# A change to a kernel

A Trainium2 kernel in raw Bass. Each change is traced through the code before it is run; then its result is given, and at the end why.

## The inputs

From the reference program:

~~~python
D_MODEL = 1024
BATCH = 1
SEQ = 512
DEPTH = 1
HEAD_DIM = 64
A_Q_HEADS = 8
A_KV_HEADS = 2
A_WINDOW = 128
B_GROUPS = ((128, 1), (512, 4), (2048, 16))
B_HEADS_PER_GROUP = 8
A_WIDTH = A_Q_HEADS * HEAD_DIM
B_WIDTH = B_HEADS_PER_GROUP * HEAD_DIM
N_BRANCHES = 2
N_BUCKETS = 32
MAX_DISTANCE = 1024
REL_HEADS = A_Q_HEADS + len(B_GROUPS) * B_HEADS_PER_GROUP
PROJ_SIZES = (A_WIDTH, A_KV_HEADS * HEAD_DIM, A_KV_HEADS * HEAD_DIM,
              len(B_GROUPS) * B_WIDTH, len(B_GROUPS) * B_WIDTH, len(B_GROUPS) * B_WIDTH,
              A_WIDTH, B_WIDTH, N_BRANCHES * D_MODEL)
IN_WIDTH = sum(PROJ_SIZES)
EPS = 1e-6
NEG_INF = -1e30
DEPTH_2 = 2
D_MIX = D_MODEL
A_HEADS = 4
A_WIDTH_2 = A_HEADS * HEAD_DIM
A_CHUNK = 128
B_HEADS = 8
B_DK = 64
B_DV = 64
B_WIDTH_2 = B_HEADS * B_DV
B_CONV = 4
B_CHUNK = 64
C_HEADS = 4
C_DK = 32
C_DV = 64
C_KEY = C_HEADS * C_DK
C_WIDTH = C_HEADS * C_DV
C_RANK = 16
C_TAU = 16.0
C_CHUNK = 64
D_FF = 2816
EPS_2 = 1e-5
def setup_inputs(seed=0):
    out = dict(first_inputs(seed))
    for name, value in second_inputs(seed + 1).items():
        if name != "x":
            out[name + "_2"] = value
    return out
def setup_inputs(seed=0):
    import zlib
    import numpy as np
    out = dict(_drawn_inputs(seed))
    spreads = {}
    factors = {'norm_gain': 8.0,
     'q_norm_a': 8.0,
     'k_norm_a': 8.0,
     'q_norm_b': 8.0,
     'k_norm_b': 8.0,
     'sink_a': 8.0,
     'b_merge': 8.0,
     'sgu_ln_g_2': 8.0,
     'sgu_ln_b_2': 58.326,
     'sgu_b_2': 3.52,
     'gdn_norm_g_2': 2.719,
     'gla_gate_up_2': 3.661,
     'gla_gate_b_2': 8.0,
     'gla_norm_g_2': 5.053}
    for name, (base, spread) in spreads.items():
        noise = np.random.default_rng([zlib.crc32(name.encode()), seed]).standard_normal(out[name].shape)
        drawn = base * np.exp(spread * noise) if base else spread * noise
        out[name] = jnp.asarray(drawn.astype(out[name].dtype))
    for name, factor in factors.items():
        out[name] = (out[name] * factor).astype(out[name].dtype)
    return out
~~~

## The kernel

This version passes the check below. Parts that the changes do not touch are left out, as marked.

~~~python
from contextlib import ExitStack
import numpy as np
import concourse.bass as bass
from concourse import mybir
F32 = mybir.dt.float32
F32R = mybir.dt.float32r
ALU = mybir.AluOpType
ACT = mybir.ActivationFunctionType
AXX = mybir.AxisListType.X
P = 128
TOK = 512
D = 1024
KT = D // P
DFF = 2816
FT = DFF // P
LAYERS = 2
ALPHA = (2.0 * LAYERS) ** 0.25
EPS2 = 1e-5
EPS_L2 = 1e-6
CH = 64
NCH = TOK // CH
PAIRS = 4
UP = 2 * FT // 2
DOWN = 2 * KT
INP = 14
OUTP = KT // 2
PER = 2 * UP + 2 * DOWN + INP + OUTP
OFF_UP1, OFF_DN1 = 0, UP
OFF_IN = UP + DOWN
OFF_OUT = OFF_IN + INP
# ... lines 31 to 33 left out
VIEW = (1, 1, 4, 4)
HALF = (128, 64, 64, 64)
WIDE = (True, True, False, False)
ORDER = (0, 2, 1, 3)
VW = (128, 256, 256, 256)
PROJ = 22
GATE0 = PROJ
MERGE0 = GATE0 + 4
BASE = MERGE0 + 12 + 4
TILES = 2 * MERGE0
UNITS = 128
def tile_kind(j):
    c, t = divmod(j, 2)
    if c >= PROJ:
        return "z", j - 2 * PROJ
    if c < 4:
        return (("q", 0), ("k", 0), ("v", 0), ("v", 0), ("q", 1), ("q", 2), ("k", 2), ("q", 3))[j]
    d, r = divmod(c - 4, 3)
    p = 4 + 2 * d + (r == 2)
    return ("v" if r == 1 else "qk"[t], p)
def q_slot(n):
    return n % 4
def k_slot(n):
    return n // 2 if n < 4 else (n + 2) % 4
def v_col(n):
    return 0 if n < 4 else 256 * ((n // 2 + 1) % 2)
QK = [j for j in range(2 * PROJ) if tile_kind(j)[0] in "qk"]
def normed_by(n):
    return 1 + max(m for m, j in enumerate(QK) if tile_kind(j) in (("q", n), ("k", n - n % 2 if n < 4 else n)))
def v_tile(n):
    return max(j for j in range(2 * PROJ) if tile_kind(j) == ("v", 0 if n < 4 else n - n % 2))
# ... lines 65 to 80 left out
SHARE, LAST = slots()
ROOT_AT = [LAST[QK[2 * i + 1]] + 3 if i else -3 for i in range(len(QK) // 2)]
MEAN_AT = [LAST[j] + 2 if m >= 2 else -4 for m, j in enumerate(QK)]
P1_QN, P1_SINK, P1_BM = 8, 12, 16
def buckets(rel):
    half, exact, far = 16, 8, 1024
    n = np.abs(rel)
    nf = np.maximum(n, exact).astype(np.float32)
    large = exact + (np.log(nf / np.float32(exact)) / np.float32(np.log(far / exact)) * np.float32(half - exact)).astype(np.int32)
    return (rel > 0) * half + np.where(n < exact, n, np.minimum(large, half - 1))
def bias_constants():
    out = np.zeros((P, 2048), np.float32)
    r = np.arange(512)
    for t, (stride, mid) in enumerate(((1, 255), (4, 127))):
        out[buckets((r - mid) * stride), 512 * t + r] = 1
    for g, (mid, step) in enumerate(((255, 1), (255, 1), (127, 1), (127, 4))):
        near = ((r - mid) % step == 0) & (np.abs(r - mid) <= HALF[g] * step)
        row, c = 8 * (g % 2), 1024 + 512 * (g // 2)
        out[row:row + 8, c:c + 512] = np.where(near, 0.0, 1e30)
    return out
def const_columns():
    at, parts = {}, []
    n = 0
    def put(name, a):
        nonlocal n
        a = np.asarray(a, np.float32).reshape(P, -1)
        at[name] = (n, a.shape[1])
        parts.append(a)
        n += a.shape[1]
# ... lines 110 to 122 left out
    put("keep", np.tile((np.arange(TOK) % CH != 0)[None, :], (P, 1)))
# ... lines 124 to 134 left out
CONST_AT, CONSTS = const_columns()
NC = CONSTS.shape[1]
PK_LN, PK_CONV, PK_GN, PK_LAN, PK_ALOG, PK_DT, PK_GB, PK_UP = 0, 48, 96, 97, 98, 99, 100, 104
NPK = 232
SG_G, SG_B, SG_BS, SG_W = 0, 256, 512, 768
NSG = 1280
LV_DVE = 4 * 8 + 4
PAIR_DVE = 13
SIGNALS = {
# ... lines 144 to 221 left out
    "qk_normed": "a tile of q or k is normed in its place",
# ... lines 223 to 269 left out
def program(nc, stream, pk, sg, consts, bias_consts, rel, p1, x_in, out):
    with ExitStack() as ctx:
        bias_dram_t = nc.dram_tensor("bias_rows", (4, 8, 512), F32)
        bias_dram = bias_dram_t.ap()
        def sem(name):
            return ctx.enter_context(nc.semaphore(name))
        def sb(name, kb, shape, dt=F32):
            return nc.alloc_sbuf_tensor_at(name, shape, dt, offset=OFS + int(kb * K1))
        OFS = (nc.sbuf_base + 31) // 32 * 32
# ... lines 279 to 300 left out
        LT = sb("LT", 144, [P, PAIRS, NCH, CH])
        Tm = sb("Tm", 152, [P, PAIRS, NCH, CH])
        TT = sb("TT", 160, [P, PAIRS, NCH, CH])
# ... lines 304 to 334 left out
        ps = nc.alloc_psum_tensor("ps", [P, 8, TOK], F32)
# ... lines 336 to 340 left out
        qg = sb("qg", 96, [P, 4, TOK])
        kg = sb("kg", 104, [P, 4, TOK])
# ... lines 343 to 368 left out
        def C(name):
            a, w = CONST_AT[name]
            return const[:, a:a + w]
        sel = C("sel").rearrange("p (a b) -> p a b", a=PAIRS)
        seln = C("seln").rearrange("p (a b) -> p a b", a=2)
        def bc(v, n=NCH):
            return v.unsqueeze(1).to_broadcast([P, n, v.shape[1]])
        def col(v):
            return v.unsqueeze(2).to_broadcast([P, v.shape[1], CH])
        def chunks(v):
            return v.rearrange("p (c t) -> p c t", t=CH)
# ... lines 380 to 384 left out
        BASE_E = (BASE - MERGE0) // 2
        E0_PER = (OFF_DN1 + OFF_DN2 - OFF_IN) // 2
        N_CHUNKS = BASE + LAYERS * PER + 2
        def n_evac(l, p, off):
            n = (min(off, OFF_DN1) + (max(off - OFF_IN, 0) if off <= OFF_DN2 else OFF_DN2 - OFF_IN)) // 2
            if p:
                n += max(min(off, OFF_IN) - OFF_DN1, 0) // 2 + max(off - OFF_DN2, 0) // 2
            return l * (E0_PER + p * 2 * KT) + BASE_E + n
        def c_no(l, off):
            return l * PER + BASE + off
        def eps_col(name):
            k = ("eps_ln", "eps2", "eps_l2").index(name)
            return cols[:, k:k + 1]
        IN_ROWS, IN_CQK, IN_CV, IN_AU, IN_AV, IN_CR, IN_Z = range(6, 13)
        def in_products_pe(l, pe, chunk_t, chunk_n, ready):
            te = nc.tensor
            for j in range(INP):
# ... lines 402 to 408 left out
                if j == IN_CQK:
                    pe.wait_ge(evac[0], n_evac(l, 0, OFF_IN) + IN_ROWS // 2 + 1)
                    te.matmul(ps[:, 4, :], params[64:80, PK_UP:PK_UP + P], rows[64:80, :], start=True, stop=True).then_inc(s["gla_logits"], 1)
                if j == IN_Z:
                    pe.wait_ge(s["spatial_pool"], l * 3 + 3)
# ... lines 414 to 474 left out
        def conv_silu(l, act, q):
            act.wait_ge(evac[q % 2], n_evac(l, q % 2, OFF_IN) + q // 2 + 1)
            nc.scalar.activation(qkv[:, 2 * q:2 * q + 2, :], qkv[:, 2 * q:2 * q + 2, :], ACT.Silu).then_inc(s["conv_silu"], 1)
# ... lines 478 to 536 left out
        def decayed_qk(l, dve):
            ve = nc.vector
            a0 = l * 16
            dve.wait_ge(s["gla_gate_act"], l * 7 + 5)
            ve.scalar_tensor_tensor(out=cqk[:, 0, :], in0=cqk[:, 0, :], scalar=32.0 ** -0.5, in1=tmp[:, 0, :], op0=ALU.mult, op1=ALU.mult).then_inc(s["gla_dve"], 1)
            ve.tensor_tensor(tmp[:, 1, :], tmp[:, 1, :], cqk[:, 1, :], ALU.mult).then_inc(s["gla_dve"], 1)
            dve.wait_ge(s["gla_gate_act"], l * 7 + 7)
            dve.wait_ge(s["gla_dve"], a0 + 6)
            ve.tensor_tensor(cqk[:, 1, :], cqk[:, 1, :], tmp[:, 2, :], ALU.mult).then_inc(s["gla_dve"], 1)
# ... lines 546 to 560 left out
        def norm_squares(act, tiles, n0, first=False, t0=0):
            for t, tile in enumerate(tiles):
                if not first:
                    act.wait_ge(s["head_ms"], n0 + t - 1)
                nc.scalar.activation(tmp[:, (t0 + t) % 2, :], tile, ACT.Square).then_inc(s["head_square"], 1)
        def norm_roots(act, tiles, n0, scale, eps, first=False, t0=0):
            for t in range(tiles):
                act.wait_ge(s["head_ms"], n0 + t + 1)
                if not first:
                    act.wait_ge(s["head_rstd"], n0 + t - 1)
                nc.scalar.activation(tmp[:, 2 + (t0 + t) % 2, :], ps[:, 6 + (t0 + t) % 2, :], ACT.Sqrt, scale=scale, bias=eps).then_inc(s["head_std"], 1)
        def heads_norm_act(act, tiles, n0, scale, eps):
            for t in range(len(tiles) + 1):
                if t < len(tiles):
                    norm_squares(act, tiles[t:t + 1], n0 + t, t0=t)
                if t:
                    norm_roots(act, 1, n0 + t - 1, scale, eps, t0=t - 1)
        def heads_norm_pe(pe, n_tiles, n0, first=False):
            for t in range(n_tiles):
                n = n0 + t
                pe.wait_ge(s["head_square"], n + 1)
                if not first:
                    pe.wait_ge(s["head_std"], n - 1)
                nc.tensor.matmul(ps[:, 6 + t % 2, :], C("head_mean"), tmp[:, t % 2, :], start=True, stop=True).then_inc(s["head_ms"], 1)
        def heads_norm_dve(dve, tiles, factors, n0, then=None, first=False):
            for t in range(len(tiles)):
# ... lines 587 to 597 left out
        def qk_tiles():
            return [qkv[:, t, :] for t in range(8)]
        def o_tiles():
            return [oT[:, pr, :] for pr in range(PAIRS)]
        def oA_tiles():
            return [oA[:, a, :] for a in range(2)]
        def mixer_pe(l, pe):
# ... lines 605 to 629 left out
            for c in range(NCH):
                b, t = 64 * (c % 2), c // 2
                for h in range(4):
                    dst = ps[64 * (h % 2):64 * (h % 2) + 64, 2 * (h // 2) + c % 2, t * CH:(t + 1) * CH]
                    te.matmul(dst, stA[32 * h:32 * h + 32, c, :], cqk[32 * h:32 * h + 32, 0, c * CH:(c + 1) * CH], start=True, stop=False)
                    mm = te.matmul(dst, cv[b:b + 64, t, 64 * h:64 * h + 64], pA[b:b + 64, h, t, :], start=False, stop=True)
            mm.then_inc(s["gla_pe"], 1)
            heads_norm_pe(pe, 2, hn + 8)
            pe.wait_ge(s["head_std"], l * 14 + 10)
            pe.sem_inc(s["apart_pe"], 1)
            for src, b0 in ((kT, 0), (vT, 4)):
                for pr in range(PAIRS):
                    for c in range(NCH):
                        for b in (0, 64):
                            mm = te.matmul(ps[b:b + 64, b0 + pr, c * CH:(c + 1) * CH], src[b:b + 64, pr, c * CH:(c + 1) * CH],
                                           C("eye64")[b:b + 64, :], start=True, stop=True)
                mm.then_inc(s["by_token_ps"], 1)
            pe.wait_ge(s["by_token_sb"], l * 2 + 2)
            pe.wait_ge(s["gate_dve"], l * 4 + 4)
            pe.wait_ge(s["gate_act"], l * 5 + 5)
            for base_, bank in ((32, 4), (0, 5)):
                for c in range(NCH):
                    for b in range(2):
                        mm = te.matmul(ps[64 * b:64 * b + 64, bank, c * PAIRS:(c + 1) * PAIRS], decay_sum[base_:base_ + 8, c * CH:(c + 1) * CH],
                                       seln[base_:base_ + 8, b, :], start=True, stop=True)
            mm.then_inc(s["columns_ps"], 1)
            for pr in range(PAIRS):
# ... lines 657 to 659 left out
                if pr >= 2:
                    pe.wait_ge(s["pair_dve"], l * PAIR_DVE * PAIRS + (pr - 2) * PAIR_DVE + 12)
                te.matmul(ps[:, b4, :], sel[32:40, pr, :], decay_sum[32:40, :], start=True, stop=True)
                te.matmul(ps[:, b4 + 1, :], sel[0:8, pr, :], decay_sum[0:8, :], start=True, stop=True)
                for c in range(NCH):
                    for b in (0, 64):
                        te.matmul(ps[b:b + 64, b4 + 2, c * CH:(c + 1) * CH], kT[b:b + 64, pr, c * CH:(c + 1) * CH],
                                  kT[b:b + 64, pr, c * CH:(c + 1) * CH], start=True, stop=True)
                for c in range(NCH):
                    for b in (0, 64):
                        mm = te.matmul(ps[b:b + 64, b4 + 3, c * CH:(c + 1) * CH], kT[b:b + 64, pr, c * CH:(c + 1) * CH],
                                       qT[b:b + 64, pr, c * CH:(c + 1) * CH], start=True, stop=True)
                mm.then_inc(s["pair_ps"], 1)
            pe.wait_ge(s["pair_dve"], (l + 1) * PAIR_DVE * PAIRS)
            pe.sem_inc(s["apart_pe"], 1)
            def level(lev, last):
                for pr in range(PAIRS):
# ... lines 677 to 679 left out
                    for c in range(NCH):
                        for b in (0, 64):
                            mm = te.matmul(ps[b:b + 64, pr, c * CH:(c + 1) * CH], tmp[b:b + 64, pr, c * CH:(c + 1) * CH],
                                           Tm[b:b + 64, pr, c, :], start=True, stop=True)
                    mm.then_inc(s["level_x"], 1)
                for pr in range(PAIRS):
# ... lines 686 to 688 left out
                    for a, (lt, rt) in enumerate(((TT, Xb), (Xb, TT))):
                        if a or not last:
                            for c in range(NCH):
                                for b in (0, 64):
                                    mm = te.matmul(ps[b:b + 64, 4 + 2 * (pr % 2) + a, c * CH:(c + 1) * CH], lt[b:b + 64, pr, c, :],
                                                   rt[b:b + 64, pr, c, :], start=True, stop=True)
                    mm.then_inc(s["level_tx"], 1)
            with pe.Fori(0, 4) as lev:
                level(lev, False)
            level(4, True)
            pe.wait_ge(s["level_t"], l * LV_DVE + 8 + LV_DVE)
            pe.wait_ge(s["factor_dve"], l * 6 + 6)
            pe.sem_inc(s["apart_pe"], 1)
            for pr in range(PAIRS):
                for c in range(NCH):
                    for b in (0, 64):
                        mm = te.matmul(ps[b:b + 64, pr, c * CH:(c + 1) * CH], bk[b:b + 64, pr, c, :], TT[b:b + 64, pr, c, :], start=True, stop=True)
            mm.then_inc(s["wu_ps"], 1)
            for pr in range(PAIRS):
                for c in range(NCH):
                    for b in (0, 64):
                        mm = te.matmul(ps[b:b + 64, 4 + pr, c * CH:(c + 1) * CH], TT[b:b + 64, pr, c, :], vN[b:b + 64, pr, c, :], start=True, stop=True)
            mm.then_inc(s["wu_ps"], 1)
            pe.wait_ge(s["wu_sb"], l * 2 + 2)
            pe.sem_inc(s["apart_pe"], 1)
            HEADS = [(pr, b) for pr in range(PAIRS) for b in (0, 64)]
            for c in range(NCH):
# ... lines 716 to 718 left out
                for pr, b in HEADS:
                    mm = te.matmul(ps[b:b + 64, 0, pr * CH:(pr + 1) * CH], nwT[b:b + 64, pr, c, :], st[b:b + 64, pr, :], start=True, stop=True)
                mm.then_inc(s["rec_u"], 1)
                if c >= 2:
# ... lines 723 to 729 left out
                for pr, b in HEADS:
                    mm = te.matmul(ps[b:b + 64, 3, pr * CH:(pr + 1) * CH], kN[b:b + 64, pr, c, :], unew[b:b + 64, pr, :], start=True, stop=True)
                mm.then_inc(s["rec_increment"], 1)
                for dst, (pr, b) in zip(out_at, HEADS):
# ... lines 734 to 779 left out
        def mix_hi(l, act, tiles):
            for k, src, name, n in tiles:
                act.wait_ge(s[name], l * {"spatial_done": 2, "delta_done": 4, "gla_done": 2}[name] + n)
                nc.scalar.activation(xh[:, k, :], src, ACT.Copy).then_inc(s["mixed_hi"], 1)
        def mix_rest(l, pool, tiles, n0):
            for m, (k, src) in enumerate(tiles):
                pool.wait_ge(s["mixed_hi"], l * 8 + n0 + m + 1)
                nc.gpsimd.tensor_tensor(xl[:, k, :], src, xh[:, k, :].bitcast(F32), ALU.subtract).then_inc(s["mixed_lo"], 1)
# ... lines 788 to 816 left out
        def mixer_dve(l, dve):
# ... lines 818 to 840 left out
            def gate(a):
                ve.tensor_tensor(cr[:, a, :], cr[:, a, :], oA[:, a, :], ALU.mult).then_inc(s["gla_done"], 1)
# ... lines 843 to 855 left out
                def done(n):
                    dve.wait_ge(s["pair_dve"], d0 + n)
# ... lines 858 to 891 left out
            def by_token(v):
                return v[:, :, :].rearrange("p c a -> p a c").unsqueeze(3).to_broadcast([P, PAIRS, NCH, CH])
# ... lines 894 to 900 left out
            def level(lev, last):
                for pr in range(PAIRS):
                    dve.wait_ge(s["level_tx"], l * 20 + lev * 4 + pr + 5)
                    for a, M in enumerate((Tm, TT)):
                        if a or not last:
                            ve.tensor_tensor(M[:, pr], M[:, pr], chunks(ps[:, 4 + 2 * (pr % 2) + a, :]), ALU.subtract).then_inc(s["level_t"], 1)
            with dve.Fori(0, 4) as lev:
                level(lev, False)
            level(4, True)
            dve.wait_ge(s["wu_ps"], l * 2 + 2)
            ve.tensor_copy(u_own[:, :, :, :], ps[:, 4:8, :].rearrange("p a (c t) -> p a c t", t=CH)).then_inc(s["wu_sb"], 1)
# ... lines 912 to 926 left out
            def gate_z(pr):
                ve.tensor_tensor(oT[:, pr, :], oT[:, pr, :], zs[:, pr, :], ALU.mult).then_inc(s["delta_done"], 1)
            dve.wait_ge(s["rec_out_sb"], l * 8 + 8)
            heads_norm_dve(dve, o_tiles(), [params[:, PK_GN:PK_GN + 1]] * 4, hn + 10, gate_z)
        def view(v, r):
            return v.rearrange("p (l r) -> p r l", r=r)
        def own(v, r):
            return v.rearrange("p (r l) -> p r l", r=r)
        def tiled(v, r):
            return view(v, r) if r == 4 else v.rearrange("p (a l) -> p a l", l=P)
        def back(v):
            return v.rearrange("p (a l) -> p a l", l=P)[:, :, ::-1]
        def gate_tile(i):
            return zg[:, i, :] if i < 6 else zg_far[:, i - 6, :]
        def unit(u):
            n, h, i = u // 8, 2 * (u // 8 % 4) + u % 8 // 4, u % 4
            return n, ORDER[n // 4], h, i
        def key_tiles(g, i):
            return [j for j in (i - 1, i, i + 1) if 0 <= j < 4] if WIDE[g] else [i]
        def bias_of(g, h, i):
            if not WIDE[g]:
                return (bias_near, bias_far)[g == 3][:, h, :]
            a = P if i == 0 else 0
            return bias_wide[:, h, a:a + P * len(key_tiles(g, i))]
        def rest(pool, n, p):
            pool.wait_ge(s["chunk_hi"], n + 1)
            pool.wait_ge(s["chunk_lo"], n)
            nc.gpsimd.tensor_tensor(wl[:, p, :], raw[:, p, :], wh[:, p, :].bitcast(F32), ALU.subtract).then_inc(s["chunk_lo"], 1)
        def block1_pool(pool):
# ... lines 956 to 962 left out
            for o in range(2):
                pool.dma_start(bias_dram[2 * o:2 * o + 2].rearrange("g h r -> (g h) r"), bias_rows[0:16, o, :]).then_inc(s["bias_dram"], 16)
            pool.wait_ge(s["bias_dram"], 32)
            def toeplitz(g, dst, m):
                src = bass.AP(bias_dram_t, g * 8 * 512, [[1, P], [512, 8], [1, m]])
                return pool.dma_start(dst[:, :, 0:m], src)
# ... lines 969 to 971 left out
            for n in range(2, MERGE0 + 2):
                rest(pool, n, n % 2)
                if n == 8:
                    pool.wait_ge(s["att_logits"], 32)
                    toeplitz(1, bias_wide, 384).then_inc(s["bias_wide"], 16)
            for pr in range(PAIRS):
# ... lines 978 to 991 left out
        X_SLOT = (0, 1, 3, 5)
        def block1_act(act, round_chunk):
            ac = nc.scalar
            def first_chunk(p):
                act.wait_ge(landed[p], 16)
                ac.activation(wh[:, p, :], raw[:, p, :], ACT.Copy).then_inc(s["chunk_hi"], 1)
# ... lines 998 to 1002 left out
            first_chunk(0)
            act.wait_ge(s["ms_x"], KT)
            act.wait_ge(s["columns_set"], 4)
            ac.activation(bsq[:, 2, :], ps[:, 5, :], ACT.Sqrt, bias=eps_col("eps_l2")).then_inc(s["rms_x"], 1)
            first_chunk(1)
            for k in range(KT):
                act.wait_ge(s["h_tile"], k + 1)
                ac.activation(xh[:, k, :], h_new[:, k % 4, :], ACT.Copy).then_inc(s["h_tile_hi"], 1)
            def copy_out(j):
                c, t = divmod(j, 2)
                kind, a = tile_kind(j)
                act.wait_ge(s["chunk_used"] if t else s["tile_done"], c + 1)
                src = ps[:, j % 2, :]
                if kind == "v":
                    w, col = VW[ORDER[a // 4]], v_col(a)
                    ac.activation(vg[:, 2 * t:2 * t + 2, col:col + w], src[:, 0:2 * w].rearrange("p (a b) -> p a b", a=2), ACT.Copy).then_inc(s["tile_copied"], 1)
                elif kind == "z":
                    if a == 6:
                        act.wait_ge(s["qk_normed"], len(QK))
                    ac.activation(gate_tile(a), src, ACT.Copy).then_inc(s["tile_copied"], 1)
                else:
                    m, r = QK.index(j), VIEW[ORDER[a // 4]]
                    if m >= 2:
                        act.wait_ge(s["qk_ms"], m - 1)
                    if kind == "q":
                        ac.activation(back(bsq[:, m % 2, :]), tiled(src, r), ACT.Square).then_inc(s["qk_square"], 1)
                        ac.activation(back(qg[:, q_slot(a), :]), tiled(src, r), ACT.Copy).then_inc(s["tile_copied"], 1)
                    else:
                        ac.activation(own(bsq[:, m % 2, :], r), view(src, r), ACT.Square).then_inc(s["qk_square"], 1)
                        ac.activation(own(kg[:, k_slot(a), :], r), view(src, r), ACT.Copy).then_inc(s["tile_copied"], 1)
            def roots(i):
                for m in (2 * i, 2 * i + 1):
                    act.wait_ge(s["qk_ms"], m + 1)
                    if m >= 2:
                        act.wait_ge(s["qk_normed"], m - 1)
                    ac.activation(bsq[:, 2 + m % 2, :], ps[:, 2 + m % 2, :], ACT.Sqrt, bias=eps_col("eps_l2")).then_inc(s["qk_std"], 1)
            for u in range(-4, UNITS + 4):
                done = [j for j in range(TILES) if LAST[j] == u - 1]
                for j in done:
                    copy_out(j)
                if u in ROOT_AT:
                    roots(ROOT_AT.index(u))
                if 0 <= u < UNITS:
                    _, g, h, i = unit(u)
                    w = P * len(key_tiles(g, i))
                    c = i * 8 + h
                    act.wait_ge(s["att_logits"], u + 1)
                    if u >= 3:
                        act.wait_ge(s["att_probs_t"], u - 2)
                    ac.activation(probs[:, u % 3, 0:w], logits[:, u % 2, 0:w], ACT.Exp, scale=-1.0, bias=neg_max[:, g, c:c + 1],
                                  accum_out=prob_sum[:, g, c:c + 1]).then_inc(s["att_probs"], 1)
                if u >= 11 and u % 8 == 3:
                    if u == 11:
                        act.wait_ge(s["bias_dram"], 32)
                    out_pair(act, u // 8 - 1)
                for j in done:
                    if j % 2:
                        round_chunk(j // 2 + 2, j // 2 % 2)
            for g in range(4):
                act.wait_ge(s["stat_ps"], g + 1)
                ac.activation(tiled(stat_rows[0:8, g, :], VIEW[g]), back(ps[0:8, 2 + g, :]), ACT.Copy).then_inc(s["stat_max"], 1)
            act.wait_ge(s["tile_copied"], TILES)
            for i in range(3):
                ac.activation(zg[:, 2 * i:2 * i + 2, :], zg[:, 2 * i:2 * i + 2, :], ACT.Silu).then_inc(s["gate_silu"], 1)
            ac.activation(zg_far[:, :, :], zg_far[:, :, :], ACT.Silu).then_inc(s["gate_silu"], 1)
            act.wait_ge(s["stat_sum"], 4 + 5)
            ac.activation(stat_rows[0:8, 9:12, :], stat_rows[0:8, 9:12, :], ACT.Exp).then_inc(s["stat_exp"], 1)
            ac.activation(stat_rows[0:8, 8, :], stat_rows[0:8, 8, :], ACT.Exp).then_inc(s["stat_exp"], 1)
            ac.activation(shared[0:8, 0, :], shared[0:8, 0, :], ACT.Exp, bias=params1[0:8, P1_SINK:P1_SINK + 1]).then_inc(s["stat_exp"], 1)
            def y_parts(pr):
                for b in range(2):
                    act.wait_ge(s["y_gated"], 2 * pr + b + 1)
                    ac.activation(yh[:, 4 * b + pr, :], group_out[:, b, pr, :], ACT.Copy).then_inc(s["y_hi"], 1)
            n = MERGE0
            for f in range(4):
                for b in range(3):
                    p = n % 2
                    act.wait_ge(s["chunk_used"], n + 1)
                    if b < 2:
                        if f and b == 0:
                            act.wait_ge(s["merge_step"], 2 * f)
                        for t in range(2):
                            c = P1_BM + 8 * b + 2 * f + t
                            ac.activation(merge[:, b, t, :], ps[:, 2 * p + t, :], ACT.Sigmoid, bias=params1[:, c:c + 1]).then_inc(
                                *((s["merge_gate"], 1) if t == 0 else (evac[p], 1)))
                    round_chunk(n + 2, p)
                    if f == 0 and b < 2:
                        for pr in ((0,), (1, 2, 3))[b]:
                            y_parts(pr)
                    n += 1
                act.wait_ge(s["merge_step"], 2 * f + 2)
                ac.activation(merge_h[:, 2 * f:2 * f + 2, :], merge[:, 2, :, :], ACT.Copy).then_inc(s["merge_hi"], 1)
            for j in range(4):
                p = n % 2
                act.wait_ge(evac[p], (n - MERGE0) // 2 + 1)
                for t in range(2):
                    k = 2 * j + t
                    ac.activation(xh[:, k, :], x[:, k, :], ACT.Copy).then_inc(s["x1_hi"], 1)
                round_chunk(n + 2, p)
                n += 1
        def out_pair(act, n):
            g = ORDER[n // 4]
            act.wait_ge(s["att_values"], 8 * n + 8)
            nc.scalar.activation(tiled(group_out[:, g, n % 4, :], VIEW[g]), back(ps[:, 7, :]), ACT.Copy).then_inc(s["att_out"], 1)
        def block1_dve(dve, rest_chunk):
# ... lines 1108 to 1125 left out
            def rstd_of(m, c0, c1):
                dve.wait_ge(s["qk_std"], m + 1)
                ve.reciprocal(bsq[:, 2 + m % 2, c0:c1], bsq[:, 2 + m % 2, c0:c1]).then_inc(s["qk_rstd"], 1)
            def normed(m):
                kind, a = tile_kind(QK[m])
                first = a < 4
                dve.wait_ge(s["qk_rstd"], 2 * m + 2)
                dve.wait_ge(s["tile_copied"], QK[m] + 1)
                dst = qg[:, q_slot(a), :] if kind == "q" else kg[:, k_slot(a), :]
                if kind == "q":
                    f = cols[:, 3:4] if first else cols[:, 4:5]
                else:
                    f = params1[:, P1_QN + 1:P1_QN + 2] if first else params1[:, P1_QN + 3:P1_QN + 4]
                ve.scalar_tensor_tensor(out=dst, in0=dst, scalar=f, in1=bsq[:, 2 + m % 2, :], op0=ALU.mult, op1=ALU.mult).then_inc(s["qk_normed"], 1)
            for m in range(2):
                rstd_of(m, 0, 256)
                rstd_of(m, 256, 512)
                normed(m)
            for u in range(UNITS + 2):
                if u < UNITS:
                    _, g, h, i = unit(u)
                    w = P * len(key_tiles(g, i))
                    c = i * 8 + h
                    if u == 0:
# ... lines 1150 to 1154 left out
                    if u == 96:
                        dve.wait_ge(s["bias_far"], 16)
                    dve.wait_ge(s["att_scores"], u + 1)
                    if u >= 2:
                        dve.wait_ge(s["att_probs"], u - 1)
                    ve.tensor_tensor_reduce(out=logits[:, u % 2, 0:w], in0=ps[:, 4 + u % 2, 0:w], in1=bias_of(g, h, i), scale=1.0, scalar=3e38,
                                            op0=ALU.add, op1=ALU.min, accum_out=neg_max[:, g, c:c + 1]).then_inc(s["att_logits"], 1)
                if u >= 2:
                    v = u - 2
                    _, g, _, i = unit(v)
                    w = P * len(key_tiles(g, i))
                    dve.wait_ge(s["att_probs_t"], v + 1)
                    if v >= 2:
# ... lines 1168 to 1237 left out
        def block1_pe(pe):
# ... lines 1239 to 1246 left out
            for o in range(2):
                mm = te.matmul(ps[0:16, 4 + 2 * o, :], rel_table[0:32, 16 * o:16 * o + 16], bias_cst[0:32, 512 * o:512 * o + 512], start=True, stop=True)
            mm.then_inc(s["bias_ps"], 1)
            def begin(n):
                pe.wait_ge(s["chunk_lo"], n + 1)
                if n >= MERGE0 + 2:
                    pe.wait_ge(evac[n % 2], (n - MERGE0) // 2)
            def features(n, kk, rh, rl, dst, w0, width, block):
                p = n % 2
                steps = [(w, r, k) for k in range(kk) for w, r in ((wh, rh), (wh, rl), (wl, rh))]
                for m, (w, r, k) in enumerate(steps):
                    mm = te.matmul(dst, w[:, p, w0 + k * block:w0 + k * block + P], r(k), start=(m == 0), stop=(m == len(steps) - 1))
                return mm
            def h_first():
                pe.wait_ge(s["chunk_lo"], 1)
                for k in range(KT):
                    pe.wait_ge(s["h_tile_lo"], k + 1)
                    for t in range(2):
                        for a, (w, r) in enumerate(((wh, xh), (wh, xl), (wl, xh))):
                            mm = te.matmul(ps[:, t, :], w[:, 0, 256 * k + P * t:256 * k + P * t + P], r[:, k, :], start=(k == 0 and a == 0), stop=(k == KT - 1 and a == 2))
                        if k == KT - 1:
                            mm.then_inc(s["chunk_used"] if t else s["tile_done"], 1)
            def tokens(v, r, t):
                if r == 1:
                    return v[:, t * P:(t + 1) * P]
                return view(v, r)[:, t, :]
# ... lines 1273 to 1275 left out
                    p = c % 2
                    kind, a = tile_kind(j)
                    if t == 0:
                        pe.wait_ge(s["chunk_lo"], c + 1)
                    pe.wait_ge(s["tile_copied"], j - 1)
                    if j - 2 in QK:
                        pe.wait_ge(s["qk_square"], QK.index(j - 2) + 1)
                    if kind == "v":
                        w, r = VW[ORDER[a // 4]], VIEW[ORDER[a // 4]]
                        for tt in (2 * t, 2 * t + 1):
                            dst = ps[:, j % 2, w * (tt % 2):w * (tt % 2) + w]
                            for k in range(KT):
                                for m, (x_, w_) in enumerate(((xh, wh), (xl, wh), (xh, wl))):
                                    mm = te.matmul(dst, tokens(x_[:, k, :], r, tt), w_[:, p, k * w:(k + 1) * w], start=(k == 0 and m == 0), stop=(k == KT - 1 and m == 2))
                                    end = tt % 2 == 1 and k == KT - 1 and m == 2
                                    if end:
                                        mm.then_inc(s["chunk_used"] if t else s["tile_done"], 1)
                                    yield end
                    else:
                        for k in range(KT):
                            for m, (w_, x_) in enumerate(((wh, xh), (wh, xl), (wl, xh))):
                                mm = te.matmul(ps[:, j % 2, :], w_[:, p, 256 * k + P * t:256 * k + P * t + P], x_[:, k, :], start=(k == 0 and m == 0), stop=(k == KT - 1 and m == 2))
                                end = k == KT - 1 and m == 2
                                if end:
                                    mm.then_inc(s["chunk_used"] if t else s["tile_done"], 1)
                                yield end
            def head_mean(m):
                pe.wait_ge(s["qk_square"], m + 1)
                if m >= 2:
                    pe.wait_ge(s["qk_std"], m - 1)
                te.matmul(ps[:, 2 + m % 2, :], C("head_mean"), bsq[:, m % 2, :], start=True, stop=True).then_inc(s["qk_ms"], 1)
            h_first()
            stream_of = h_tiles()
            for j in range(2, 6):
                while not next(stream_of):
                    pass
                if j == 2:
                    head_mean(0)
                    head_mean(1)
            pe.wait_ge(s["bias_row"], 2)
            for u in range(UNITS + 3):
                fill = SHARE[u]
                if u < UNITS:
                    n, g, h, i = unit(u)
                    js = key_tiles(g, i)
                    b = 64 * (h % 2)
                    if u % 8 == 0:
                        pe.wait_ge(s["qk_normed"], normed_by(n))
                    if u >= 2:
                        pe.wait_ge(s["att_logits"], u - 1)
                    te.matmul(ps[:, 4 + u % 2, 0:P * len(js)], qg[b:b + 64, q_slot(n), i * P:(i + 1) * P], kg[b:b + 64, k_slot(n), js[0] * P:(js[-1] + 1) * P],
                              start=True, stop=True).then_inc(s["att_scores"], 1)
                for _ in range(fill // 2):
                    next(stream_of)
                if 2 <= u < UNITS + 2:
                    v = u - 2
                    _, g, _, i = unit(v)
                    pe.wait_ge(s["att_probs"], v + 1)
                    if v >= 1:
                        pe.wait_ge(s["att_probs_sb"], v)
                    for a in range(len(key_tiles(g, i))):
                        mm = te.transpose(ps[:, 6, a * P:(a + 1) * P], probs[:, v % 3, a * P:(a + 1) * P], C("ident"))
                    mm.then_inc(s["att_probs_t"], 1)
                if u >= 3:
                    v = u - 3
                    n, g, h, i = unit(v)
                    pe.wait_ge(s["att_probs_sb"], v + 1)
                    if v % 8 == 0:
                        pe.wait_ge(s["tile_copied"], v_tile(n) + 1)
                        if n:
                            pe.wait_ge(s["att_out"], n)
                    js = key_tiles(g, i)
                    hv = v_col(n) + 64 * (h // 4 if g == 0 else h % 4)
                    b = 64 * (h % 2)
                    for a, j in enumerate(js):
                        mm = te.matmul(ps[b:b + 64, 7, i * P:(i + 1) * P], vg[:, j, hv:hv + 64], probs_t[:, v % 2, a * P:(a + 1) * P],
                                       start=(a == 0), stop=(a == len(js) - 1))
                    mm.then_inc(s["att_values"], 1)
                for m, a in enumerate(MEAN_AT):
                    if a == u:
                        head_mean(m)
                for _ in range(fill - fill // 2):
                    next(stream_of)
            pe.wait_ge(s["qk_std"], len(QK))
            pe.wait_ge(s["att_logits"], UNITS)
            pe.wait_ge(s["att_probs"], UNITS)
            for kind, src, banks in ((0, neg_max, (2, 3, 4, 5)), (1, prob_sum, (6, 7, 2, 3))):
                for g in range(4):
                    if kind and g == 0:
                        pe.wait_ge(s["att_probs_sb"], UNITS)
                        pe.wait_ge(s["att_out"], 16)
                    if kind and g == 2:
                        pe.wait_ge(s["stat_max"], 2)
                    for i in range(4):
                        mm = te.transpose(ps[0:8, banks[g], i * P:(i + 1) * P], src[:, g, 8 * i:8 * i + 8], C("ident"))
                    mm.then_inc(s["stat_ps"], 1)
            def h_tile(n, t):
                mm = features(n, KT, lambda k: xh[:, k, :], lambda k: xl[:, k, :], ps[:, 2 * (n % 2) + t, :], t * P, P, 256)
                if t:
                    mm.then_inc(s["chunk_used"], 1)
            def factors(pr):
                if pr:
                    pe.wait_ge(s["y_weighted"], 4 * pr)
                for g in range(4):
                    mm = te.matmul(ps[:, 4 + g, :], sel[0:8, pr, :], stat_rows[0:8, 8 + g, :], start=True, stop=True)
                mm.then_inc(s["y_factor"], 1)
            n = MERGE0
            begin(n)
            pe.wait_ge(s["tile_copied"], TILES)
            h_tile(n, 0)
            h_tile(n, 1)
            pe.wait_ge(s["stat_max"], 4)
            pe.wait_ge(s["stat_sum"], 4)
            begin(n + 1)
            h_tile(n + 1, 0)
            pe.wait_ge(s["stat_factor"], 7)
            factors(0)
            h_tile(n + 1, 1)
            for pr in range(1, PAIRS):
                factors(pr)
            for f in range(4):
                if f:
                    for c in (n, n + 1):
                        begin(c)
# ... lines 1400 to 1447 left out
            def hidden_rest(l, w, i):
                n = l * 22 + w * 11 + i + 1
                pool.wait_ge(s["hidden_hi"], n)
                gp.tensor_tensor(hl[:, bass.ds(i * 2, 2), :], hidden[:, :, :], hh[:, bass.ds(i * 2, 2), :].bitcast(F32), ALU.subtract).then_inc(s["hidden_lo"], 1)
            def down_rests(l, off):
                with pool.Fori(0, KT) as f:
                    for p in range(2):
                        rest(pool, c_no(l, off) + f * 2 + p + 2, p)
            def norm_rest(l, w):
                for k in range(0, KT, 2):
                    pool.wait_ge(s["ln_hi"], l * 24 + w * 8 + k + 1)
                    pool.wait_ge(s["ln_x"], l * 24 + w * 8 + k // 2 + 1)
                    gp.tensor_tensor(xl[:, k, :], x[:, k, :], xh[:, k, :].bitcast(F32), ALU.subtract).then_inc(xr[0], 1)
# ... lines 1461 to 1483 left out
            def round_chunk(n, p):
                act.wait_ge(landed[p], (n - p) * 8 + 16)
                act.wait_ge(s["chunk_used"], n - 1)
                ac.activation(wh[:, p, :], raw[:, p, :], ACT.Copy).then_inc(s["chunk_hi"], 1)
            def up(l, w, i, off):
                n = c_no(l, off) + i * 2
                act.wait_ge(s["chunk_used"], n + 1)
                act.wait_ge(evac[1], n_evac(l, 1, off) + i)
                ac.activation(silu_t[:, :, :], ps[:, 0:2, :], ACT.Silu).then_inc(evac[0], 1)
                round_chunk(n + 2, 0)
                act.wait_ge(evac[1], n_evac(l, 1, off) + i + 1)
                ac.activation(hh[:, bass.ds(i * 2, 2), :], hidden[:, :, :], ACT.Copy).then_inc(s["hidden_hi"], 1)
                round_chunk(n + 3, 1)
# ... lines 1497 to 1537 left out
            def rest_chunk(n, p):
                dve.wait_ge(s["chunk_hi"], n + 1)
                ve.tensor_tensor(wl[:, p, :], raw[:, p, :], wh[:, p, :].bitcast(F32), ALU.subtract).then_inc(s["chunk_lo"], 1)
            def up(l, w, i, off):
                n = c_no(l, off) + i * 2
                rest_chunk(n + 2, 0)
                dve.wait_ge(s["chunk_used"], n + 2)
                dve.wait_ge(evac[0], n_evac(l, 0, off) + i + 1)
                dve.wait_ge(s["hidden_lo"], l * 22 + w * 11 + i + 1)
                ve.tensor_tensor(hidden[:, :, :], ps[:, 2:4, :], silu_t[:, :, :], ALU.mult).then_inc(evac[1], 1)
                rest_chunk(n + 3, 1)
            def down(l, w, i, off):
                for q in range(2):
                    f = i * 2 + q
                    n = c_no(l, off) + i * 4 + q * 2
                    dve.wait_ge(s["chunk_used"], n + 2)
                    xf = x[:, bass.ds(f, 1), :].rearrange("p a t -> p (a t)")
                    ve.scalar_tensor_tensor(out=xf, in0=ps[:, 2 * q, :], scalar=0.5 / ALPHA, in1=xf, op0=ALU.mult, op1=ALU.add).then_inc(evac[1], 1)
                    dve.wait_ge(evac[1], n_evac(l, 1, off) + f + 1)
                    dve.wait_ge(s["z_sum"], l * 27 + w * 9 + f + 1)
                    ve.tensor_tensor(zacc[:, :], zacc[:, :], xf, ALU.add).then_inc(s["z_sum"], 1)
# ... lines 1559 to 1618 left out
        def _(pe):
            te = nc.tensor
            def accumulate(dst, ks, wslice, rh, rl, start, stop):
                steps = []
                for k in ks:
                    steps += [(wh, rh, k), (wh, rl, k), (wl, rh, k)]
                for m, (w, r, k) in enumerate(steps):
                    mm = te.matmul(dst, wslice(w, k), r(k), start=(start and m == 0), stop=(stop and m == len(steps) - 1))
                return mm
            def chunk_t(l, off, i, p, cols=256, order=range(KT), ready=None):
# ... lines 1629 to 1639 left out
                for j in range(cols // P):
                    mm = accumulate(ps[:, 2 * p + j, :], range(KT),
                                    lambda w, k: w[:, p, k * cols + j * P:k * cols + (j + 1) * P],
                                    lambda k: xh[:, k, :], lambda k: xl[:, k, :], True, True)
                mm.then_inc(s["chunk_used"], 1)
            def chunk_n(l, off, i, p):
                n = c_no(l, off) + i
                pe.wait_ge(s["chunk_lo"], n + 1)
                for t in range(4):
                    steps = [(xx, w, k) for k in range(KT) for xx, w in ((xh, wh), (xl, wh), (xh, wl))]
                    dst = ps[:, 2 * p + t // 2, 256 * (t % 2):256 * (t % 2) + 256]
                    for m, (a, w, k) in enumerate(steps):
                        mm = te.matmul(dst, a[:, k, t * P:(t + 1) * P], w[:, p, k * 256:(k + 1) * 256],
                                       start=(m == 0), stop=(m == len(steps) - 1))
                mm.then_inc(s["chunk_used"], 1)
            def up(l, w, i, off, ready=None):
                for p in range(2):
                    pe.wait_ge(evac[p], n_evac(l, p, off) + i)
                    chunk_t(l, off, i * 2 + p, p, ready=None if p else ready)
            def normed(l, w):
                return lambda k: pe.wait_ge(xr[k % 2], l * 12 + w * 4 + k // 2 + 1)
            def down(l, w, i, off):
                for q in range(2):
                    pe.wait_ge(evac[1], n_evac(l, 1, off) + i * 2 + q - 1)
                    for p in range(2):
                        n = c_no(l, off) + i * 4 + q * 2 + p
                        pe.wait_ge(s["chunk_lo"], n + 1)
                        if p and q == 0:
                            pe.wait_ge(s["hidden_lo"], l * 22 + w * 11 + 12)
                        mm = accumulate(ps[:, 2 * q, :], range(11), lambda w_, k: w_[:, p, k * P:(k + 1) * P],
                                        lambda k: hh[:, 11 * p + k, :], lambda k: hl[:, 11 * p + k, :], p == 0, p == 1)
                        mm.then_inc(s["chunk_used"], 1)
            def norm(l, w):
                pe.wait_ge(s["z_sum"], l * 27 + w * 9 + 9)
                te.matmul(ps[:, 4, :], C("feat_mean"), zacc[:, :], start=True, stop=True).then_inc(s["ln_mean"], 1)
                for k in range(KT):
                    pe.wait_ge(s["ln_square"], l * 24 + w * 8 + k + 1)
                    te.matmul(ps[:, 5, :], C("feat_mean"), sq[:, k % 4, :], start=(k == 0), stop=(k == KT - 1)).then_inc(s["ln_var"], 1)
# ... lines 1678 to 1707 left out
def blocks(w, cols):
    k, n = w.shape
    return w.reshape(k // P, P, n // cols, cols).transpose(2, 1, 0, 3).reshape(n // cols, P, k // P * cols)
def pad(c):
    out = np.zeros(c.shape[:2] + (2048,), c.dtype)
    out[:, :, :c.shape[2]] = c
    return out
def up_chunks(w1, w3):
    return np.stack([blocks(w1, 256), blocks(w3, 256)], 1).reshape(-1, P, 2048)
def down_chunks(w2):
    b = w2.reshape(2, FT // 2, P, KT, P).transpose(3, 0, 2, 1, 4).reshape(2 * KT, P, FT // 2 * P)
    return pad(b)
def layer_chunks(a, l):
    w = a["w_in_2"][l]
    small = np.zeros((D, P), w.dtype)
    small[:, 64:80] = w[:, 3344:3360]
    small[:, 32:40] = w[:, 2568:2576]
    small[:, 0:8] = w[:, 2560:2568]
    order = [blocks(w[:, c:c + 256], 256) for c in (512, 768, 1024, 1280, 1536, 1792)]
    order += [pad(blocks(small, P))] + [blocks(w[:, c:c + 256], 256) for c in (2576, 2832, 0, 256, 3088, 2048, 2304)]
    return [up_chunks(a["ffn1_w1_2"][l], a["ffn1_w3_2"][l]), down_chunks(a["ffn1_w2_2"][l])] + order + [
        blocks(a["w_out_2"][l], 256), up_chunks(a["ffn2_w1_2"][l], a["ffn2_w3_2"][l]), down_chunks(a["ffn2_w2_2"][l])]
# ... lines 1730 to 1752 left out
    def two(a, i, b, j):
        return blocks(np.concatenate([a[:, P * i:P * i + P], b[:, P * j:P * j + P]], 1), 256)
# ... lines 1755 to 1767 left out
def first_params(a):
    p = np.zeros((P, 32), np.float32)
    p[:, 0:8] = a["norm_gain"][0].reshape(KT, P).T
    for m, name in enumerate(("q_norm_a", "k_norm_a", "q_norm_b", "k_norm_b")):
        p[:, P1_QN + m] = np.concatenate([a[name][0]] * 2)
    p[0:8, P1_SINK] = a["sink_a"][0]
    p[:, P1_BM:P1_BM + 16] = a["b_merge"][0].reshape(16, P).T
    return p
# ... lines 1776 to 1791 left out
def kernel(**inputs):
    import concourse.bacc as bacc
    from concourse.bass_utils import run_bass_kernel_spmd
    nc = bacc.Bacc("TRN2", target_bir_lowering=False, num_devices=1)
    arrays = lay_out({name: np.asarray(v) for name, v in inputs.items()})
    aps = {name: nc.dram_tensor(name, v.shape, F32, kind="ExternalInput").ap() for name, v in arrays.items()}
    out = nc.dram_tensor("out", (P, KT, TOK), F32, kind="ExternalOutput").ap()
    program(nc, out=out, **aps)
    r = run_bass_kernel_spmd(nc, [arrays], core_ids=[0])
    y = r.results[0]["out"]
    return np.ascontiguousarray(y.transpose(2, 1, 0)).reshape(1, TOK, D)
~~~

## The check

Each version is built for the chip and then run in the instruction-level simulator with its race detector on. The run must end, and the outputs must be finite and agree with the reference within bounds. A version can fail by a data race, a semaphore race, a deadlock, NaN or inf, wrong values, a read of memory that it has not written, or a refusal by the build. The simulator fills memory that was never written with NaN and refuses most reads of bytes that still belong to an earlier tile.

## Change 1, to the kernel above

~~~diff
--- before.py
+++ after.py
@@ -1315,18 +1315,6 @@
             pe.wait_ge(s["bias_row"], 2)
             for u in range(UNITS + 3):
                 fill = SHARE[u]
-                if u < UNITS:
-                    n, g, h, i = unit(u)
-                    js = key_tiles(g, i)
-                    b = 64 * (h % 2)
-                    if u % 8 == 0:
-                        pe.wait_ge(s["qk_normed"], normed_by(n))
-                    if u >= 2:
-                        pe.wait_ge(s["att_logits"], u - 1)
-                    te.matmul(ps[:, 4 + u % 2, 0:P * len(js)], qg[b:b + 64, q_slot(n), i * P:(i + 1) * P], kg[b:b + 64, k_slot(n), js[0] * P:(js[-1] + 1) * P],
-                              start=True, stop=True).then_inc(s["att_scores"], 1)
-                for _ in range(fill // 2):
-                    next(stream_of)
                 if 2 <= u < UNITS + 2:
                     v = u - 2
                     _, g, _, i = unit(v)
@@ -1351,10 +1339,20 @@
                         mm = te.matmul(ps[b:b + 64, 7, i * P:(i + 1) * P], vg[:, j, hv:hv + 64], probs_t[:, v % 2, a * P:(a + 1) * P],
                                        start=(a == 0), stop=(a == len(js) - 1))
                     mm.then_inc(s["att_values"], 1)
+                if u < UNITS:
+                    n, g, h, i = unit(u)
+                    js = key_tiles(g, i)
+                    b = 64 * (h % 2)
+                    if u % 8 == 0:
+                        pe.wait_ge(s["qk_normed"], normed_by(n))
+                    if u >= 2:
+                        pe.wait_ge(s["att_logits"], u - 1)
+                    te.matmul(ps[:, 4 + u % 2, 0:P * len(js)], qg[b:b + 64, q_slot(n), i * P:(i + 1) * P], kg[b:b + 64, k_slot(n), js[0] * P:(js[-1] + 1) * P],
+                              start=True, stop=True).then_inc(s["att_scores"], 1)
                 for m, a in enumerate(MEAN_AT):
                     if a == u:
                         head_mean(m)
-                for _ in range(fill - fill // 2):
+                for _ in range(fill):
                     next(stream_of)
             pe.wait_ge(s["qk_std"], len(QK))
             pe.wait_ge(s["att_logits"], UNITS)
~~~

### Trace

1. The diff, hunk by hunk.
   - Hunk 1 removes the score block from the top of `for u in range(UNITS + 3)` in `block1_pe`: waits on `qk_normed` and `att_logits`, a matmul into bank 4 + u % 2, and the increment of `att_scores`. It also removes the first `fill // 2` pulls of `stream_of`.
   - Hunk 2 puts the same score block after the value matmuls (bank 7, `att_values`) and before `head_mean`. It replaces the second partial pull with `range(fill)`, which feeds banks 0 and 1.
   - Operands, banks and totals are unchanged. Only the order on PE alters: transpose(u-2), values(u-3), scores(u), means, full fill.

2. Fill count. `fill // 2 + (fill - fill // 2)` equals `fill`, so the same tiles are finished by the end of each u. `slots` is left out, so the exact SHARE values are not visible. ACT copies tiles with `LAST[j] == u - 1`, which belong to an earlier PE trip.

3. First trips. At u = 0 and 1 only scores run, into banks 4 and 5. At u = 2 the transpose of unit 0 waits `att_probs` >= 1. That needs exp(0), then logits(0), then `att_scores` >= 1, which trip 0 issued. Scores(2) then waits `att_logits` >= 1 before overwriting bank 4. Bank reuse therefore keeps its guard.

4. Does a transpose need the score that now follows it? Transpose(v = u-2) waits `att_probs` >= u-1 and `att_probs_sb` >= u-2. The second comes from DVE's copy of unit u-3, made in DVE trip u-1 after logits(u-1), which waits `att_scores` >= u. Scores(u-1) came in PE trip u-1, so the transpose is served without scores(u).

5. Do the values need it through `att_probs_sb`? Values(v = u-3) waits `att_probs_sb` >= u-2, again DVE trip u-1. It needs transpose(u-3), issued in PE trip u-1. The ordinary trip closes. Trip u = 3, with v = 0, adds `tile_copied` >= `v_tile(0) + 1`; the tiles for n = 0 are early ones, and `if n:` skips the `att_out` wait.

6. The remaining wait in that block, for v % 8 == 0 and n >= 1, is `pe.wait_ge(s["att_out"], n)`. Its first occurrence is v = 8, so PE trip u = 11, n = 1, threshold 1. Who raises `att_out` to 1?
   - The increment is in `out_pair`: `nc.scalar.activation(tiled(group_out...), back(ps[:, 7, :]), ACT.Copy).then_inc(s["att_out"], 1)`.
   - ACT calls it under `if u >= 11 and u % 8 == 3`, with argument `u // 8 - 1`. The first call is u = 11, argument 0.
   - The calls run u = 11, 19, ..., 131, which makes 16. This agrees with the later `pe.wait_ge(s["att_out"], 16)`, so there is no spare increment elsewhere.

7. What stands before that call on ACT? In the same trip, u = 11, the code first emits `act.wait_ge(s["att_logits"], u + 1)`, threshold 12, and exp(11). `out_pair` comes after it in ACT's stream. The Trainium skill's PSUM page states that the ScalarE queue is strict FIFO, so the copy cannot pass the blocked exp.
   - `att_logits` = 12 comes from DVE's logits(11), which waits `att_scores` >= u + 1 = 12.
   - Each score matmul adds 1, so scores 0 to 10 leave `att_scores` at 11. The twelfth is scores(11).

8. Where is scores(11) now? In PE trip 11 it follows values(8), whose wait is `att_out` >= 1. The cycle is: PE holds at `att_out` >= 1; ACT holds at `att_logits` >= 12; DVE holds at `att_scores` >= 12; PE would give that only after its hold. Before the change, scores(11) was emitted ahead of values(8) in the same trip, which broke this cycle.

9. Could anything slip past? PE's wait is an instruction in its stream ahead of scores(11). The only reordering the skill grants PE is pulling LDWEIGHTS ahead; matmuls stay in program order. `out_pair(0)` itself needs `att_values` >= 8, met by values(7) in PE trip 10, so the missing link is solely exp(11). The same pattern would recur at u = 19, 27 and onward.

10. Remaining places. `head_mean` now precedes the whole fill, but it needs squares of tiles with LAST = u - 2, already issued. Parts of `block1_act` and `block1_dve` are left out; the lines of the cycle are all printed.

11. Weighing. No overlapping access without a guard was found in the trips before 11. The circular wait at u = 11 depends on no timing and holds on every schedule, so the forecast is that the run stops in the attention loop with PE, ACT and DVE each waiting on the next.

Verdict before the run: it deadlocks (chance of passing: 2 in 100).

### Result

The version deadlocked.

~~~text
DeadlockException: Deadlock detected!
simulate(): machine quiescent with 29 timeline(s) still parked — deadlock:
  Core 0: ACT waits for DVE, DVE waits for PE, PE waits for ACT.
  The program has branches, so an instruction said to be still to come may never run.
  Core 0: ACT is stuck at I-903 (EventSemaphore, just before kernel.py:1052): att_logits (Sem187) is 11 and must be >= 12. DVE I-12482 (ISA, kernel.py:1160) wo
~~~

## Trying a fix

Steps 6 to 8 found this. ACT is parked with `att_logits` at 11 of 12, the wait of exp(11), ahead of `out_pair(0)`; PE needs that copy's `att_out` before values(8), hence before scores(11). The message is cut after the start of DVE's line. Copying out ahead of exp keeps PE's new order.

~~~diff
--- before.py
+++ after.py
@@ -1038,4 +1038,8 @@
                     ac.activation(bsq[:, 2 + m % 2, :], ps[:, 2 + m % 2, :], ACT.Sqrt, bias=eps_col("eps_l2")).then_inc(s["qk_std"], 1)
             for u in range(-4, UNITS + 4):
+                if u >= 11 and u % 8 == 3:
+                    if u == 11:
+                        act.wait_ge(s["bias_dram"], 32)
+                    out_pair(act, u // 8 - 1)
                 done = [j for j in range(TILES) if LAST[j] == u - 1]
                 for j in done:
@@ -1052,8 +1056,4 @@
                     ac.activation(probs[:, u % 3, 0:w], logits[:, u % 2, 0:w], ACT.Exp, scale=-1.0, bias=neg_max[:, g, c:c + 1],
                                   accum_out=prob_sum[:, g, c:c + 1]).then_inc(s["att_probs"], 1)
-                if u >= 11 and u % 8 == 3:
-                    if u == 11:
-                        act.wait_ge(s["bias_dram"], 32)
-                    out_pair(act, u // 8 - 1)
                 for j in done:
                     if j % 2:
~~~

At u = 11 the copy now needs only `att_values` >= 8, from values(7) in PE trip 10, and the early `bias_dram` DMAs. Then `att_out` reaches 1 with no exp(11), and so on for all 16 copies. The count and the guard of bank 7 stay. The risks are an overlay of `group_out` that relied on exp's later wait, and left-out `slots` or DVE lines that relied on scores before values; both look small. Chance of passing: 85 in 100.

The patched version passed the check.

The run confirms that `out_pair` ahead of exp breaks the ring; the patched version was not run on a chip. The patch cures the fault and keeps PE's new order. In those trips `copy_out` and exp(u), where they run, queue behind the `att_values` wait, though only exp(u) had to follow `out_pair`. Emitting scores between transpose and values on PE would be another place, at the price of part of the change.

## Why change 1 failed

The deciding rule comes from the code: each engine's stream halts at its wait. Before the change, scores(11) stood ahead of values(8), so logits(11) and exp(11) could finish whatever PE's wait did. The Trainium skill's page on debugging hangs lists unsatisfiable semaphore waits as a cause of kernel hangs, so a chip would likely hang as well (not run).

The trace in hindsight. The forecast was right. Steps 6 to 8 decided it, and the run of the patched version bears them out.

Step 3 says "At u = 0 and 1 only scores run". That is false as worded: the trip also holds `head_mean` and `for _ in range(fill)`, with counts resting on the left-out `slots`. Of the three attention blocks it is true.

Step 6 infers "no spare increment elsewhere" from a >= 16 wait; 16 calls match, but such a wait alone excludes no further increment, and parts of the engine programs are left out. Step 6 also calls `att_out` the remaining wait for n >= 1, but the wait on `tile_copied` stands there for those n too. At u = 11 its threshold is `v_tile(1) + 1` = 4, the same as at u = 3, so it plays no part in the cycle.

These counts hold: 16 calls from 11 to 131, and values(7) in trip 10.

To carry over. When a change moves a producer later on one engine past a wait, follow that wait to the engine that meets it, and check whether an earlier wait in that engine's stream needs, directly or through other engines, the producer just moved.
